# A change to a kernel

A Trainium2 kernel in Tile for eight cores. Each change is traced through the code before it is run; then its result is given, and at the end why.

## The inputs

From the reference program:

~~~python
D_MODEL = 2048
BATCH = 1
SEQ = 256
DEPTH = 1
D_PLE = 256
D_MIX = D_MODEL
POOL_WIDTH = D_MIX // 2
POOL_GROUPS = 4
POOL_GC = POOL_WIDTH // POOL_GROUPS
POOL_WINDOWS = (2, 4, 8, 16)
ATTN_HEADS = 8
HEAD_DIM = 128
ATTN_WIDTH = ATTN_HEADS * HEAD_DIM
IDX_HEADS = 16
IDX_DIM = 64
TOPK_MAX = 256
N_BUCKETS = 32
MAX_DISTANCE = 128
D_FF = 5632
CONV_WIDTH = 3
Q_BLOCK = 128
EPS = 1e-6
IN_SIZES = (POOL_WIDTH, ATTN_WIDTH, ATTN_WIDTH, ATTN_WIDTH,
            IDX_HEADS * IDX_DIM, IDX_DIM, IDX_HEADS)
D_IN = sum(IN_SIZES)
kernel_name = "hymba_pool_dsa_convffn_ple"
_drawn_inputs = setup_float32
def setup_float32(seed: int = 0) -> dict:
    key = jax.random.key(0)
    ks = jax.random.split(key, 20)
    f32 = jnp.float32
    nrm = lambda k, shape, scale: jax.random.normal(k, shape, f32) * scale
    return {
        "x": nrm(ks[0], (BATCH, SEQ, D_MODEL), 1.0),
        "p": nrm(ks[1], (DEPTH, BATCH, SEQ, D_PLE), 1.0),
        "g_mix": 1.0 + nrm(ks[2], (DEPTH, D_MODEL), 0.02),
        "w_in": nrm(ks[3], (DEPTH, D_MODEL, D_IN), D_MODEL ** -0.5),
        "w_pool": nrm(ks[4], (DEPTH, POOL_GROUPS, POOL_GC, POOL_GC), POOL_GC ** -0.5),
        "pool_scale": 1.0 + nrm(ks[5], (DEPTH, POOL_WIDTH), 0.02),
        "rel_bias": nrm(ks[6], (N_BUCKETS, ATTN_HEADS), 0.5),
        "w_out": nrm(ks[7], (DEPTH, D_MIX, D_MODEL), D_MIX ** -0.5),
        "g_ffn": 1.0 + nrm(ks[8], (DEPTH, D_MODEL), 0.02),
        "w_up": nrm(ks[9], (DEPTH, D_MODEL, 2 * D_FF), D_MODEL ** -0.5),
        "conv_w": 1.0 / CONV_WIDTH + nrm(ks[10], (DEPTH, CONV_WIDTH, 2 * D_FF), 0.2),
        "conv_b": nrm(ks[11], (DEPTH, 2 * D_FF), 0.01),
        "w_down": nrm(ks[12], (DEPTH, D_FF, D_MODEL), D_FF ** -0.5),
        "g_ple": 1.0 + nrm(ks[13], (DEPTH, D_MODEL), 0.02),
        "w_ple_gate": nrm(ks[14], (DEPTH, D_MODEL, D_MODEL), D_MODEL ** -0.5),
        "w_ple_proj": nrm(ks[15], (DEPTH, D_PLE, D_MODEL), D_PLE ** -0.5),
        "g_final": 1.0 + nrm(ks[16], (D_MODEL,), 0.02),
    }
def setup_float32(seed=0):
    import zlib
    import numpy as np
    out = dict(_drawn_inputs(seed))
    spreads = {}
    factors = {'g_mix': 2.865,
     'pool_scale': 5.534,
     'g_ffn': 8.0,
     'conv_b': 22.703,
     'g_ple': 64.0,
     'g_final': 8.433}
    for name, (base, spread) in spreads.items():
        noise = np.random.default_rng([zlib.crc32(name.encode()), seed]).standard_normal(out[name].shape)
        drawn = base * np.exp(spread * noise) if base else spread * noise
        out[name] = __import__('jax').numpy.asarray(drawn.astype(out[name].dtype))
    for name, factor in factors.items():
        out[name] = (out[name] * factor).astype(out[name].dtype)
    return out
def setup_inputs():
    return {k: jnp.asarray(v).astype(jnp.bfloat16) for k, v in setup_float32(0).items()}
~~~

## The kernel

This version passes the check below.

~~~python
import math
import numpy as np
import concourse.bass as bass
from concourse import mybir
BF = mybir.dt.bfloat16
FH = mybir.dt.float16
F32 = mybir.dt.float32
AF = mybir.ActivationFunctionType
ALU = mybir.AluOpType
AX = mybir.AxisListType
C = ("core_a", "core_b", "hbm")
G = [list(range(8))]
NEG = -1e30
SENT = -3e38
EPS = 1e-6
def input_shard_spec():
    return {
        "w_pool": (None, ("core_a", "core_b"), None, "hbm"),
        "pool_scale": (None, C),
        "rel_bias": (None, C),
        "w_out": (None, None, C),
        "g_ffn": (None, C),
        "w_down": (None, None, C),
        "g_ple": (None, C),
        "w_ple_gate": (None, None, C),
        "w_ple_proj": (None, None, C),
        "g_final": (C,),
    }
def _t5_bucket(n):
    n = np.maximum(n, 0)
    nf = np.maximum(n, 1).astype(np.float32)
    large = 16 + (np.log(nf / np.float32(16)) / np.float32(math.log(8.0)) * np.float32(16)).astype(np.int32)
    large = np.minimum(large, 31)
    return np.where(n < 16, n, large)
def _bf(a):
    import ml_dtypes
    return np.ascontiguousarray(a.astype(np.float32).astype(ml_dtypes.bfloat16))
def _consts():
    ident = np.eye(128)
    m = np.arange(128)
    e = (m[:, None] % 32 == np.arange(32)[None, :]).astype(np.float32)
    hs = np.zeros((128, 132))
    for h in range(16):
        hs[64 + h, 0:128] = m // 32 == h // 4
        hs[h, 128 + h % 4] = 1.0
    j = np.arange(512)
    dist = 255 - j
    onehot = np.zeros((128, 512))
    b = _t5_bucket(dist)
    for jj in range(511):
        if dist[jj] >= 0:
            onehot[b[jj], jj] = 1.0
        else:
            onehot[32, jj] = 1.0
    shared = np.concatenate([ident, e, onehot, hs], axis=1)
    cm = np.zeros((8, 32, 256))
    s = np.arange(256)
    for r in range(8):
        for a in range(2):
            for p in range(16):
                q = a * 128 + r * 16 + p
                cm[r, a * 16 + p] = np.where(s <= q, -s * 2.0 ** -100, -1e32)
    band = np.zeros((4, 256, 256))
    for g, w in enumerate((2, 4, 8, 16)):
        for t in range(256):
            lo = max(t + 1 - w, 0)
            band[g, lo:t + 1, t] = 1.0 / (t + 1 - lo)
            band[g, t, t] -= 1.0
    return _bf(shared), _bf(cm), _bf(band)
def kernel(tc, ins, outs):
    nc = tc.nc
    import contextlib
    with contextlib.ExitStack() as st:
        sb = st.enter_context(tc.sbuf_pool(name="sb", bufs=1))
        psA = st.enter_context(tc.psum_pool(name="psA", bufs=4))
        psB = st.enter_context(tc.psum_pool(name="psB", bufs=1))
        E = mybir.EngineType
        with tc.manual_schedule(engines={E.PE, E.Activation, E.DVE, E.SP}):
            _body(tc, nc, ins, outs, sb, psA, psB)
def _body(tc, nc, ins, outs, sb, psA, psB):
    c_sh, c_cm, c_band = _consts()
    d_sh = nc.inline_tensor(c_sh, name="c_sh")
    d_cm = nc.inline_tensor(c_cm, name="c_cm")
    d_band = nc.inline_tensor(c_band, name="c_band")
    def T(shape, dt, name, tag=None):
        return sb.tile(shape, dt, name=name, tag=tag or name)
    def mm(out, lhsT, rhs, start, stop):
        return nc.tensor.matmul(out, lhsT=lhsT, rhs=rhs, start=start, stop=stop)
    class Block:
        def __init__(self, stream, outs):
            self.ctx = tc.collective(replica_groups=G, shared_outs=outs, sems=len(outs), stream=stream)
            self.cc = self.ctx.__enter__()
            self.left = list(self.cc.sems)
        def __call__(self, dst, src, pat, kind="repeat", **sizes):
            r = self.left.pop(0)
            n = self.cc.remote_dma_broadcast_einops(dst, src, remote_sem=r, sizes=sizes or None, **{kind: pat})
            self.cc.wait_inc(r, n, acquire=[dst])
            if not self.left:
                self.ctx.__exit__(None, None, None)
            return self.cc.last_trigger
    chain = []
    def bulk(out, in_, depth=4, after=None):
        i = nc.sync.dma_start(out=out, in_=in_)
        deps = [chain[-depth]] if len(chain) >= depth else []
        for d in deps + ([after] if after is not None else []):
            tc.add_manual_dep(i.ins, d.ins.name, mybir.DependencyInfo(
                mybir.DependencyClass.Sync, mybir.DependencyReason.DATA), reason="pace")
        chain.append(i)
        return i
    def parts(t, src, n=2, after=None):
        s = 16 // n
        for i in range(n):
            bulk(t[:, s * i:s * i + s], src[:, s * i:s * i + s], after=after if i == 0 else None)
    xtok = T([128, 2, 2048], BF, "xtok", "big0")
    x2d = ins["x"][0].rearrange("(a p) c -> p a c", p=128)
    rows = T([16, 128], BF, "rows")
    rows2 = T([16, 128], BF, "rows2")
    csh = T([128, 804], BF, "csh")
    rel1 = T([32, 1], BF, "rel1")
    nc.scalar.dma_start(out=csh[:, 0:160], in_=d_sh[:, 0:160])
    nc.scalar.dma_start(out=rows[0:16], in_=ins["g_mix"][0].rearrange("(k p) -> k p", p=128))
    nc.scalar.dma_start(out=rel1[:], in_=ins["rel_bias"][:, :])
    for j in range(4):
        nc.sync.dma_start(out=xtok[:, :, 512 * j:512 * j + 512], in_=x2d[:, :, 512 * j:512 * j + 512])
    pid = nc.sync.partition_id()
    pid_a = nc.scalar.partition_id()
    ident = csh[:, 0:128]
    esel = csh[:, 128:160]
    onehot = csh[0:33, 160:672]
    blk = csh[64:80, 672:800].rearrange("h (j n) -> h j n", j=4)
    hsel = csh[0:16, 800:804]
    win = ins["w_in"][0].rearrange("(k p) c -> p k c", p=128)
    wqi = T([128, 8, 256], BF, "wqi", "h0")
    src = win[:, bass.ds((pid_a % 2) * 8, 8), bass.ds((pid_a // 2) * 256 + 4096, 256)]
    for i in range(2):
        nc.scalar.dma_start(out=wqi[:, 4 * i:4 * i + 4], in_=src[:, 4 * i:4 * i + 4])
    nc.sync.dma_start(out=csh[0:80, 160:804], in_=d_sh[0:80, 160:804])
    wki = T([128, 16, 80], BF, "wki", "wki")
    for i in range(2):
        bulk(wki[:, 8 * i:8 * i + 8], win[:, 8 * i:8 * i + 8, 5120:5200])
    cm = T([32, 256], BF, "cm")
    nc.sync.dma_start(out=cm[:], in_=d_cm[bass.ds(pid, 1)].rearrange("r p s -> (r p) s"))
    wrm = T([128, 256], BF, "wrm", "frow")
    nc.vector.memset(wrm[:], 1.0)
    nc.gpsimd.memset(rows2[:], 0.0)
    ones_f = T([128, 128], F32, "ones_f")
    nc.vector.memset(ones_f[:], 1.0)
    junk = T([128, 2], F32, "junk")
    nc.scalar.copy(junk[:], ones_f[:, 0:2])
    ones_b = T([128, 1], BF, "ones_b")
    nc.vector.memset(ones_b[:], 1.0)
    mhalf = T([128, 2], F32, "mhalf")
    nc.vector.memset(mhalf[:], -0.5)
    relf = T([33, 128], BF, "relf")
    nc.vector.memset(relf[32:33], NEG)
    uts = [T([128, 258], F32, f"u{i}") for i in range(4)]
    for i in range(4):
        nc.gpsimd.memset(uts[i][:, 0:2], 0.0)
    swap = T([64, 64], F32, "swap")
    for h in range(2):
        nc.gpsimd.tensor_copy(swap[:, 32 * h:32 * h + 32], ident[0:64, 32 - 32 * h:64 - 32 * h])
    pid_g = nc.gpsimd.partition_id()
    nc.gpsimd.dma_start(out=rows2[0:2], in_=ins["g_ffn"][0].rearrange("(k p) -> k p", p=128))
    nc.gpsimd.dma_start(out=rows2[2:4], in_=ins["g_ple"][0].rearrange("(k p) -> k p", p=128))
    nc.gpsimd.dma_start(out=rows2[4:5], in_=ins["pool_scale"][:, :])
    crow = T([4, 2, 704], BF, "crow")
    for gv in range(2):
        nc.gpsimd.dma_start(out=crow[0:3, gv], in_=ins["conv_w"][0][:, bass.ds(pid_g * 704 + gv * 5632, 704)])
        nc.gpsimd.dma_start(out=crow[3:4, gv], in_=ins["conv_b"][:, bass.ds(pid_g * 704 + gv * 5632, 704)])
    ps_wrm = psB.tile([128, 256], F32, name="ps_wrm", tag="small")
    def warm(n):
        for _ in range(n):
            mm(ps_wrm[:], wrm[:, 0:128], wrm[:], True, True)
    warm(12)
    wrm2 = T([128, 1], F32, "wrm2")
    gps = psB.tile([128, 16], BF, name="gps", tag="lg")
    gcol = T([128, 16], F32, "gcol")
    gcol2 = T([128, 16], F32, "gcol2")
    gffn = lambda b: gcol2[:, b:1 + b]
    gple = lambda b: gcol2[:, 2 + b:3 + b]
    pscale = gcol2[:, 4:5]
    def rstd_from(ss_ap, name):
        ms = T([128, 2], F32, name + "_ms")
        nc.vector.tensor_scalar(out=ms[:], in0=ss_ap, scalar1=1.0 / 2048, scalar2=EPS, op0=ALU.mult, op1=ALU.add)
        r = T([128, 2], F32, name)
        nc.gpsimd.tensor_tensor(out=r[:], in0=ms[:], in1=mhalf[:], op=ALU.pow)
        return r
    def diag(r, name, act=False):
        dg = T([128, 2, 128], F32, name + "_dg")
        for a in range(2):
            if act:
                nc.scalar.activation(dg[:, a], ident, AF.Copy, scale=r[:, a:a + 1])
            else:
                nc.vector.tensor_scalar(out=dg[:, a], in0=ident, scalar1=r[:, a:a + 1], scalar2=None, op0=ALU.mult)
        return dg
    def bcast_row(dg, name):
        ps = psB.tile([128, 256], F32, name=name + "_ps", tag="small")
        mm(ps[:], ones_f[:], dg[:].rearrange("p a t -> p (a t)"), True, True)
        o = T([128, 256], F32, name)
        nc.vector.tensor_copy(o[:], ps[:])
        return o
    hT = T([128, 16, 256], FH, "hT", "big1")
    sqj = T([128, 4, 1024], BF, "sqj", "big2")
    ss4 = T([128, 2, 2], F32, "ss4")
    for j in range(4):
        ps_t4 = psA.tile([128, 4, 256], BF, name="ps_t4", tag="mm")
        for i in range(4):
            for a in range(2):
                k = 4 * j + i
                nc.tensor.transpose(ps_t4[:, i, 128 * a:128 * a + 128], xtok[:, a, 128 * k:128 * k + 128], ident)
        if j == 0:
            nc.tensor.transpose(gps[:], rows[0:16], ident[0:16, 0:16])
            nc.vector.tensor_copy(gcol[:], gps[:])
        nd = 2
        nc.vector.tensor_tensor(out=hT[:, 4 * j:4 * j + nd], in0=ps_t4[:, 0:nd],
                                in1=gcol[:, 4 * j:4 * j + nd].unsqueeze(2).to_broadcast([128, nd, 256]), op=ALU.mult)
        for i in range(nd, 4):
            nc.scalar.activation(hT[:, 4 * j + i], ps_t4[:, i], AF.Copy, scale=gcol[:, 4 * j + i:4 * j + i + 1])
    nc.vector.tensor_copy(relf[0:32], rel1[:].to_broadcast([32, 128]))
    def square(a, hh, eng):
        xs = xtok[:, a, 1024 * hh:1024 * hh + 1024]
        if eng == "act":
            nc.scalar.activation(sqj[:, 2 * a + hh], xs, AF.Square, accum_out=ss4[:, a, hh:hh + 1])
        else:
            nc.vector.scalar_tensor_tensor(out=sqj[:, 2 * a + hh], in0=xs, scalar=1.0, in1=xs, op0=ALU.mult, op1=ALU.mult,
                                           accum_out=ss4[:, a, hh:hh + 1])
    ps_qi = [psB.tile([128, 256], F32, name=f"ps_qi{cb}", tag=f"acc{cb}") for cb in range(2)]
    warm(5)
    pid_t = nc.tensor.partition_id()
    pid_v = nc.vector.partition_id()
    hown = hT[:, bass.ds((pid_t % 2) * 8, 8), :]
    for k in range(8):
        for cb in range(2):
            t_qi = mm(ps_qi[cb][:], wqi[:, k, 128 * cb:128 * cb + 128], hown[:, k], k == 0, k == 7)
    square(0, 0, "act")
    square(1, 0, "dve")
    qiS = T([128, 8, 2, 2, 16], FH, "qiS")
    nc.vector.tensor_copy(qiS[:, :, 0].rearrange("f s a p -> f a s p"), ps_qi[0][:].rearrange("f (a s p) -> f a s p", a=2, s=8))
    nc.scalar.copy(qiS[:, :, 1].rearrange("f s a p -> f a s p"), ps_qi[1][:].rearrange("f (a s p) -> f a s p", a=2, s=8))
    qi2 = T([128, 8, 2, 32], FH, "qi2")
    msk = T([128, 2, 256], BF, "msk")
    poolT = T([128, 8, 256], BF, "poolT", "pt")
    attT = T([128, 8, 256], BF, "attT", "h4")
    ex1 = Block("a", [qi2[:], msk[:], poolT[:], attT[:]])
    ex1(qi2[:].rearrange("f r c n -> f r (c n)"), qiS[:].rearrange("f s c a p -> f (s c a p)"),
             "R f (S n) -> S f R n", "rearrange", n=64)
    square(0, 1, "act")
    square(1, 1, "dve")
    ss1 = T([128, 2], F32, "ss1")
    wq = T([128, 16, 128], BF, "wq", "h1")
    wk = T([128, 16, 128], BF, "wk", "h2")
    wv = T([128, 16, 128], BF, "wv", "h3")
    wu = T([128, 16, 256], BF, "wu", "big3")
    src = win[:, :, bass.ds((pid // 2) * 256, 256)]
    bulk(wu[:, 0:4], src[:, 0:4])
    bulk(wu[:, 4:8], src[:, 4:8])
    bulk(wu[:, 8:12], src[:, 8:12], after=t_qi)
    bulk(wu[:, 12:16], src[:, 12:16])
    parts(wk, win[:, :, bass.ds(pid * 128 + 2048, 128)], 4)
    ps_ki = psA.tile([80, 256], F32, name="ps_ki", tag="mm")
    for k in range(16):
        mm(ps_ki[:], wki[:, k], hT[:, k], k == 0, k == 15)
    ps_f = psB.tile([128, 512], F32, name="ps_f", tag="lg")
    mm(ps_f[:], relf[:], onehot, True, True)
    frow = T([128, 511], BF, "frow")
    kiT = T([128, 256], FH, "kiT")
    wsel2 = T([16, 4, 2, 16], FH, "wsel2")
    nc.scalar.activation(kiT[64:128], ps_ki[0:64], AF.Copy, scale=1.0 / 32)
    nc.vector.tensor_tensor(out=ss1[:], in0=ss4[:, :, 0], in1=ss4[:, :, 1], op=ALU.add)
    r1 = rstd_from(ss1[:], "r1")
    dg1 = diag(r1, "r1", act=True)
    nc.scalar.copy(frow[:], ps_f[:, 0:511])
    fdram = nc.dram_tensor("fdram", [66048], BF)
    nc.sync.dma_start(out=fdram[0:128 * 511].rearrange("(p j) -> p j", p=128), in_=frow[:])
    parts(wq, win[:, :, bass.ds(pid * 128 + 1024, 128)], 4)
    bias = T([128, 2, 256], BF, "bias")
    for a in range(2):
        off = 255 - 128 * a
        src = fdram[off:off + 510 * 128].rearrange("(p j) -> p j", j=510)[:, 0:256]
        nc.sync.dma_start(out=bias[:, a], in_=src)
    band = T([128, 2, 256], BF, "band")
    bulk(band[:], d_band[bass.ds(pid // 2, 1)].rearrange("g (a p) t -> p (g a) t", p=128))
    wpl = T([128, 2, 128], BF, "wpl")
    bulk(wpl[:], ins["w_pool"][0, 0].rearrange("(a p) d -> p a d", p=128))
    parts(wv, win[:, :, bass.ds(pid * 128 + 3072, 128)], 4)
    xot = T([128, 2, 256], BF, "xot")
    nc.vector.tensor_scalar(out=kiT[0:64], in0=ps_ki[0:64], scalar1=1.0 / 32, scalar2=None, op0=ALU.mult)
    wrow = ps_ki[64:80].rearrange("h (a s p) -> h a s p", a=2, s=8)[:, :, bass.ds(pid_v, 1), :].rearrange("h a s p -> h s a p")
    nc.vector.tensor_tensor(out=wsel2[:].rearrange("h j a p -> h j a p"), in0=wrow.to_broadcast([16, 4, 2, 16]),
                            in1=blk.rearrange("h j (a p) -> h j a p", a=2), op=ALU.mult)
    qi = T([128, 2, 4, 32], FH, "qi")
    qv = qi2[:].rearrange("f (j h) c n -> f h c j n", h=2)
    nc.vector.tensor_tensor(out=qi[:], in0=qv[:, 0], in1=qv[:, 1], op=ALU.add)
    warm(6)
    nc.scalar.copy(wrm2[:], ps_wrm[:, 0:1])
    ps_w = psB.tile([128, 4], F32, name="ps_w", tag="acc1")
    mm(ps_w[:], wsel2[:].rearrange("h j a p -> h (j a p)"), hsel, True, True)
    ew = T([128, 4, 32], FH, "ew")
    nc.vector.tensor_tensor(out=ew[:], in0=esel.unsqueeze(1).to_broadcast([128, 4, 32]),
                            in1=ps_w[:].unsqueeze(2).to_broadcast([128, 4, 32]), op=ALU.mult)
    rl_t = T([128, 4, 256], FH, "rl_t")
    ps_sc = psB.tile([32, 256], F32, name="ps_sc", tag="acc0")
    mm(ps_sc[:], ident[0:32, 0:32], cm[:], True, False)
    pss = []
    for cb in range(2):
        for par in range(2):
            ps_d = psA.tile([128, 256], F32, name="ps_d", tag="mm")
            mm(ps_d[:], qi[64 * par:64 * par + 64, cb].rearrange("f j n -> f (j n)"), kiT[64 * par:64 * par + 64], True, True)
            pss.append(ps_d)
    for g in range(4):
        if g == 1:
            nc.vector.tensor_scalar(out=rl_t[:, g], in0=pss[g][:], scalar1=0.0, scalar2=None, op0=ALU.max)
        else:
            nc.scalar.activation(rl_t[:, g], pss[g][:], AF.Relu)
    r1B = bcast_row(dg1, "r1B")
    for g in (0, 1, 2, 3):
        mm(ps_sc[:], ew[:, g], rl_t[:, g], False, g == 3)
    def proj(w, name, k0, k1, ps=None):
        if ps is None:
            ps = psA.tile([128, 256], F32, name="ps_" + name, tag="mm")
        for k in range(k0, k1):
            mm(ps[:], w[:, k], hT[:, k], k == 0, k == 15)
        return ps
    sc = T([64, 128], F32, "sc")
    scw = T([64, 128], F32, "scw")
    for h in range(2):
        nc.vector.tensor_tensor(out=sc[32 * h:32 * h + 32], in0=ps_sc[:, 128 * h:128 * h + 128],
                                in1=r1B[0:32, 128 * h:128 * h + 128], op=ALU.mult)
    srt = T([64, 64], F32, "srt")
    for i in range(8):
        src = scw if i else sc
        nc.vector.max(srt[:, 8 * i:8 * i + 8], src[:])
        if i < 7:
            t_msk = nc.vector.match_replace(out=scw[:], in_to_replace=srt[:, 8 * i:8 * i + 8], in_values=src[:], imm_value=SENT)
    ps_sw = psB.tile([64, 64], F32, name="ps_sw", tag="acc1")
    ps_u = [psA.tile([128, 256], F32, name="ps_u", tag="mm") for _ in range(2)]
    def u_part(a, k0, k1):
        for k in range(k0, k1):
            mm(ps_u[a][:], hT[:, k, 128 * a:128 * a + 128], wu[:, k], k == 0, k == 15)
    ut = T([128, 2, 256], BF, "ut")
    for a in range(2):
        u_part(a, 0, 16)
        nc.scalar.activation(ut[:, a], ps_u[a][:], AF.Copy, scale=r1[:, a:a + 1])
    ps_k = proj(wk, "k", 0, 13)
    mm(ps_sw[:], swap[:], srt[:], True, True)
    proj(wk, "k", 13, 16, ps_k)
    kTr = T([128, 256], F32, "kTr")
    nc.scalar.copy(kTr[:], ps_k[:])
    kT = T([128, 256], BF, "kT")
    qT = T([128, 256], BF, "qT")
    ps_q = proj(wq, "q", 0, 16)
    nc.scalar.activation(junk[:], mhalf[:], AF.Exp)
    srm = T([64, 64], F32, "srm")
    nc.vector.tensor_tensor(out=srm[:], in0=srt[:], in1=ps_sw[:, ::-1], op=ALU.max)
    thr = T([64, 1], F32, "thr")
    nc.vector.tensor_reduce(out=thr[:], in_=srm[:], axis=AX.X, op=ALU.min)
    mk = T([32, 256], BF, "mk")
    for h in range(2):
        nc.vector.tensor_scalar(out=mk[:, 128 * h:128 * h + 128], in0=sc[32 * h:32 * h + 32],
                                scalar1=thr[32 * h:32 * h + 32, 0:1], scalar2=NEG, op0=ALU.is_lt, op1=ALU.mult)
    ex1(msk[:], mk[:], "R (a p) f -> S (R p) a f", a=2, p=16)
    bulk(xot[:], x2d[:, :, bass.ds(pid * 256, 256)], after=t_msk)
    wo = T([128, 16, 256], BF, "wo")
    wo_src = ins["w_out"][0].rearrange("(k p) c -> p k c", p=128)
    for k in (0, 4, 8, 12):
        bulk(wo[:, k:k + 4], wo_src[:, k:k + 4])
    nc.vector.tensor_tensor(out=kT[:], in0=kTr[:], in1=r1B[:], op=ALU.mult)
    nc.vector.scalar_tensor_tensor(out=qT[:], in0=ps_q[:], scalar=128.0 ** -0.5, in1=r1B[:], op0=ALU.mult, op1=ALU.mult)
    plT = T([128, 2, 256], BF, "plT")
    ps_p = [psA.tile([128, 256], F32, name="ps_p", tag="mm") for _ in range(2)]
    for cb in range(2):
        for a in range(2):
            mm(ps_p[cb][:], ut[:, a, 128 * cb:128 * cb + 128], band[:, a], a == 0, a == 1)
        nc.scalar.copy(plT[:, cb], ps_p[cb][:])
    ps_l = [psB.tile([128, 256], F32, name=f"ps_l{a}", tag=("lg", "acc0")[a]) for a in range(2)]
    for a in range(2):
        n = 128 + 128 * a
        mm(ps_l[a][:, 0:n], qT[:, 128 * a:128 * a + 128], kT[:, 0:n], True, False)
        mm(ps_l[a][:, 0:n], ident, bias[:, a, 0:n], False, False)
    for a in range(2):
        n = 128 + 128 * a
        mm(ps_l[a][:, 0:n], ident, msk[:, a, 0:n], False, True)
    g2ps = psB.tile([128, 16], BF, name="g2ps", tag="small")
    nc.tensor.transpose(g2ps[:], rows2[:], ident[0:16, 0:16])
    nc.vector.tensor_copy(gcol2[:], g2ps[:])
    P = T([128, 2, 256], BF, "P")
    nmx = T([128, 2], F32, "nmx")
    ssum = T([128, 2], F32, "ssum")
    rinv = T([128, 2], F32, "rinv")
    for a in range(2):
        n = 128 + 128 * a
        nc.vector.reduce_max(nmx[:, a:a + 1], ps_l[a][:, 0:n], axis=AX.X, negate=True)
        nc.scalar.activation(P[:, a, 0:n], ps_l[a][:, 0:n], AF.Exp, bias=nmx[:, a:a + 1], accum_out=ssum[:, a:a + 1])
    for a in range(2):
        n = 128 + 128 * a
        nc.vector.reciprocal(rinv[:, a:a + 1], ssum[:, a:a + 1])
        nc.vector.tensor_scalar(out=P[:, a, 0:n], in0=P[:, a, 0:n], scalar1=rinv[:, a:a + 1], scalar2=None, op0=ALU.mult)
    vt = T([128, 2, 128], BF, "vt")
    ps_v = [psA.tile([128, 128], F32, name="ps_v", tag="mm") for _ in range(2)]
    for k in range(16):
        mm(ps_v[0][:], hT[:, k, 0:128], wv[:, k], k == 0, k == 15)
    ps_y = psA.tile([128, 256], F32, name="ps_y", tag="mm")
    for cb in range(2):
        mm(ps_y[:], wpl[:, cb], plT[:, cb], cb == 0, cb == 1)
    yT = T([128, 256], BF, "yT")
    nc.scalar.activation(yT[:], ps_y[:], AF.Copy, scale=pscale)
    ex1(poolT[:], yT[:], "R p f -> S p R f")
    nc.scalar.activation(vt[:, 0], ps_v[0][:], AF.Copy, scale=r1[:, 0:1])
    for k in range(16):
        mm(ps_v[1][:], hT[:, k, 128:256], wv[:, k], k == 0, k == 15)
    nc.vector.tensor_scalar(out=vt[:, 1], in0=ps_v[1][:], scalar1=r1[:, 1:2], scalar2=None, op0=ALU.mult)
    PT = T([128, 2, 256], BF, "PT")
    ps_t = psB.tile([128, 3, 128], BF, name="ps_t", tag="small")
    nc.tensor.transpose(ps_t[:, 0], P[:, 0, 0:128], ident)
    nc.tensor.transpose(ps_t[:, 1], P[:, 1, 0:128], ident)
    nc.tensor.transpose(ps_t[:, 2], P[:, 1, 128:256], ident)
    nc.vector.tensor_copy(PT[:, 0], ps_t[:, 0:2].rearrange("p a t -> p (a t)"))
    nc.scalar.copy(PT[:, 1, 128:256], ps_t[:, 2])
    ps_o = psA.tile([128, 256], F32, name="ps_o", tag="mm")
    mm(ps_o[:], vt[:, 0], PT[:, 0], True, False)
    t_att = mm(ps_o[:, 128:256], vt[:, 1], PT[:, 1, 128:256], False, True)
    aT = T([128, 256], BF, "aT")
    nc.vector.tensor_copy(aT[:], ps_o[:])
    ex1(attT[:], aT[:], "R p f -> S p R f")
    ps_xo = psA.tile([128, 2, 256], BF, name="ps_xo", tag="mm")
    for b in range(2):
        for a in range(2):
            nc.tensor.transpose(ps_xo[:, b, 128 * a:128 * a + 128], xot[:, a, 128 * b:128 * b + 128], ident)
    nc.scalar.activation(junk[:], mhalf[:], AF.Silu)
    xown = T([128, 2, 256], BF, "xown")
    nc.scalar.copy(xown[:], ps_xo[:])
    xog = T([128, 2, 256], F32, "xog")
    for b in range(2):
        nc.scalar.activation(xog[:, b], ps_xo[:, b], AF.Copy, scale=gffn(b))
    x1 = T([128, 2, 256], F32, "x1")
    x1g = T([128, 2, 256], BF, "x1g")
    sq1 = T([128, 2, 256], BF, "sq1")
    x1a = T([128, 2, 8, 256], BF, "x1a", "big2")
    sall2 = T([128, 8, 2], F32, "sall2")
    ex2 = Block("x", [x1a[:, 0], x1a[:, 1], sall2[:]])
    ps_x = [psB.tile([128, 256], F32, name=f"ps_x{b}", tag=f"acc{b}") for b in range(2)]
    for b in range(2):
        for r in range(8):
            mm(ps_x[b][:], wo[:, r, 128 * b:128 * b + 128], poolT[:, r], r == 0, False)
    for b in range(2):
        for r in range(8):
            mm(ps_x[b][:], wo[:, 8 + r, 128 * b:128 * b + 128], attT[:, r], False, r == 7)
        nc.vector.scalar_tensor_tensor(out=x1g[:, b], in0=ps_x[b][:], scalar=gffn(b), in1=xog[:, b], op0=ALU.mult, op1=ALU.add)
        ex2(x1a[:, b], x1g[:, b], "R p f -> S p R f")
        t_x1 = nc.vector.tensor_tensor(out=x1[:, b], in0=ps_x[b][:], in1=xown[:, b], op=ALU.add)
        nc.scalar.activation(sq1[:, b], x1[:, b], AF.Square)
    def local_stats(sq, name):
        ps = psB.tile([128, 2], F32, name=name + "_ps", tag="small")
        for a in range(2):
            for b in range(2):
                mm(ps[:, a:a + 1], sq[:, b, 128 * a:128 * a + 128], ones_b[:], b == 0, b == 1)
        s = T([128, 2], F32, name + "_s")
        nc.vector.tensor_copy(s[:], ps[:])
        return s
    trig = []
    def gather_stats(ex, sall, s, name):
        trig.append(ex(sall[:], s[:], "R p f -> S p R f"))
        tot = T([128, 2], F32, name + "_tot")
        nc.vector.reduce_sum(tot[:], sall[:].rearrange("p r f -> p f r"), axis=AX.X)
        return rstd_from(tot[:], name)
    r2 = gather_stats(ex2, sall2, local_stats(sq1, "r2"), "r2")
    dg2 = diag(r2, "r2")
    t_r2 = trig[-1]
    hloc = T([128, 6, 256], BF, "hloc")
    hall = [T([128, 8, 256], BF, f"hall{i}", f"h{i}") for i in range(5)]
    htail = T([64, 8, 256], BF, "htail", "pt")
    wup = T([128, 2, 8, 2, 704], BF, "wup")
    wup_src = ins["w_up"][0].rearrange("(r b p) c -> p b r c", p=128, b=2)
    wup_n = []
    def wup_load(b, gv, c0, c1):
        for i in range(2):
            gate_on = {1: t_att, 4: t_x1}.get(len(wup_n))
            wup_n.append(0)
            bulk(wup[:, b, 4 * i:4 * i + 4, gv, c0:c1],
                 wup_src[:, b, 4 * i:4 * i + 4, bass.ds(pid * 704 + gv * 5632 + c0, c1 - c0)], after=gate_on)
    for b in range(2):
        for gv in range(2):
            wup_load(b, gv, 0, 256)
    for gv in range(2):
        for b in range(2):
            wup_load(b, gv, 256, 704)
    ptok = T([128, 2, 256], BF, "ptok")
    bulk(ptok[:], ins["p"][0, 0].rearrange("(a p) c -> p a c", p=128))
    wpr = T([128, 2, 256], BF, "wpr")
    bulk(wpr[:], ins["w_ple_proj"][0].rearrange("(k p) c -> p k c", p=128))
    wdn = T([128, 5, 8, 256], BF, "wdn")
    wdt = T([64, 8, 256], BF, "wdt")
    wd_src = ins["w_down"][0].rearrange("(r m) c -> m r c", m=704)
    for b in range(5):
        for hh in range(2):
            bulk(wdn[:, b, 4 * hh:4 * hh + 4], wd_src[128 * b:128 * b + 128, 4 * hh:4 * hh + 4])
    bulk(wdt[:], wd_src[640:704])
    gfin = T([128, 256], BF, "gfin")
    bulk(gfin[:], ins["g_final"][None, :].to_broadcast([128, 256]))
    wg = T([128, 16, 256], BF, "wg", "big3")
    parts(wg, ins["w_ple_gate"][0].rearrange("(k p) c -> p k c", p=128), 4)
    wtl = T([128, 2, 8, 2, 64], BF, "wtl", "wki")
    tc.hold_ready_signals(G, t_r2.ins, stream="h")
    ex3 = Block("h", [h[:] for h in hall] + [htail[:]])
    ps_dn = [psB.tile([128, 256], F32, name=f"ps_dn{b}", tag=f"acc{b}") for b in range(2)]
    def up_w(u, b, r):
        if u < 10:
            return wup[:, b, r, u % 2, 128 * (u // 2):128 * (u // 2) + 128]
        return wtl[:, b, r].rearrange("p g c -> p (g c)")
    ups = {}
    def up_half(u, b):
        if b == 0:
            ups[u] = psA.tile([128, 256], F32, name="ps_up", tag="mm")
        for r in range(8):
            mm(ups[u][:], up_w(u, b, r), x1a[:, b, r], b == 0 and r == 0, b == 1 and r == 7)
    res = {}
    ORDER = (0, 1, 2, 3, 4, 6, 8, 5, 7, 9, 10)
    wcol = lambda u, j: cwt[:, (u % 2) * 5 + u // 2 if u < 10 else 10, j:j + 1]
    accs = {}
    def post_a(u):
        uu = uts[ORDER.index(u) % 4]
        nc.vector.tensor_tensor(out=uu[:, 2:258], in0=ups[u][:], in1=r2B[:], op=ALU.mult)
        a = sb.tile([128, 256], F32, name="a", tag="a", bufs=4)
        nc.scalar.activation(a[:], uu[:, 2:258], AF.Identity, bias=wcol(u, 3), scale=wcol(u, 2))
        accs[u] = a
    def post_b(u):
        uu, a = uts[ORDER.index(u) % 4], accs[u]
        stt = lambda o, i, sc_, i2: nc.vector.scalar_tensor_tensor(out=o, in0=i, scalar=sc_, in1=i2, op0=ALU.mult, op1=ALU.add)
        stt(a[:], uu[:, 1:257], wcol(u, 1), a[:])
        if u < 10:
            stt(a[:], uu[:, 0:256], wcol(u, 0), a[:])
            if u % 2 == 0:
                sg = sb.tile([128, 256], BF, name="sg", tag="sg", bufs=4)
                nc.scalar.activation(sg[:], a[:], AF.Silu)
                res[u] = sg
            else:
                hb = u // 2
                nc.vector.tensor_tensor(out=hloc[:, hb], in0=res[u - 1][:], in1=a[:], op=ALU.mult)
                trig.append(ex3(hall[hb][:], hloc[:, hb], "R p f -> S p R f"))
        else:
            sg = sb.tile([128, 256], BF, name="sg", tag="sg", bufs=4)
            vsh = T([64, 256], F32, "vsh", "frow")
            stt(a[0:64], uu[0:64, 0:256], cwt[0:64, 10, 0:1], a[0:64])
            nc.scalar.activation(sg[0:64], a[0:64], AF.Silu)
            stt(vsh[:], uu[64:128, 0:256], cwt[64:128, 10, 0:1], a[64:128])
            nc.vector.tensor_tensor(out=hloc[0:64, 5], in0=sg[0:64], in1=vsh[:], op=ALU.mult)
            trig.append(ex3(htail[:], hloc[0:64, 5], "R p f -> S p R f"))
    def post(u):
        post_a(u)
        if u > 0:
            post_b(ORDER[ORDER.index(u) - 1])
    ple = T([128, 2, 256], F32, "ple", "rl_t")
    pT = T([128, 2, 256], BF, "pT", "qiS")
    def p_feat():
        ps_pt = psB.tile([128, 2, 256], BF, name="ps_pt", tag="small")
        for k in range(2):
            for a in range(2):
                nc.tensor.transpose(ps_pt[:, k, 128 * a:128 * a + 128], ptok[:, a, 128 * k:128 * k + 128], ident)
        nc.scalar.copy(pT[:], ps_pt[:])
    def ple_tok():
        for a in range(2):
            ps_e = psB.tile([128, 256], F32, name="ps_e", tag=("small", "lg")[a])
            for k in range(2):
                mm(ps_e[:], pT[:, k, 128 * a:128 * a + 128], wpr[:, k], k == 0, k == 1)
            nc.scalar.copy(ple[:, a], ps_e[:])
    for u in range(4):
        up_half(u, 0)
    ctail = T([4, 2, 64], BF, "ctail")
    nc.scalar.copy(ctail[:], crow[:, :, 640:704])
    ps_c = psB.tile([128, 11, 4], BF, name="ps_c", tag="lg")
    for gv in range(2):
        for b in range(5):
            nc.tensor.transpose(ps_c[:, gv * 5 + b], crow[:, gv, 128 * b:128 * b + 128], ident[0:4, 0:4])
    nc.tensor.transpose(ps_c[:, 10], ctail[:].rearrange("j g c -> j (g c)"), ident[0:4, 0:4])
    cwt = T([128, 11, 4], F32, "cwt")
    nc.scalar.copy(cwt[:], ps_c[:])
    up_half(0, 1)
    r2B = bcast_row(dg2, "r2B")
    post(0)
    for u in range(1, 4):
        up_half(u, 1)
        post(u)
    x1gp = T([128, 2, 256], F32, "x1gp", "crow")
    for u in ORDER[4:]:
        up_half(u, 0)
        up_half(u, 1)
        post(u)
        if u == 7:
            nc.vector.tensor_copy(wtl[:], wup[:, :, :, :, 640:704])
        if u == 5:
            p_feat()
        if u == 7:
            ple_tok()
        if u == 4:
            for b in range(2):
                nc.scalar.activation(x1gp[:, b], x1[:, b], AF.Copy, scale=gple(b))
    post_b(10)
    nc.scalar.activation(junk[:], mhalf[:], AF.Sigmoid)
    x2 = T([128, 2, 256], F32, "x2")
    x2g = T([128, 2, 256], BF, "x2g", "kTr")
    sq2 = T([128, 2, 256], BF, "sq2", "qTr")
    x2a = T([128, 2, 8, 256], BF, "x2a", "big0")
    sall3 = T([128, 8, 2], F32, "sall3")
    tc.hold_ready_signals(G, trig[-1].ins, stream="y")
    ex4 = Block("y", [x2a[:, 0], x2a[:, 1], sall3[:]])
    def dn(b, hb):
        for r in range(8):
            if hb < 5:
                mm(ps_dn[b][:], wdn[:, hb, r, 128 * b:128 * b + 128], hall[hb][:, r], hb == 0 and r == 0, False)
            else:
                mm(ps_dn[b][:], wdt[:, r, 128 * b:128 * b + 128], htail[:, r], False, r == 7)
    def dn_out(b):
        nc.vector.scalar_tensor_tensor(out=x2g[:, b], in0=ps_dn[b][:], scalar=gple(b), in1=x1gp[:, b], op0=ALU.mult, op1=ALU.add)
        ex4(x2a[:, b], x2g[:, b], "R p f -> S p R f")
        nc.vector.tensor_tensor(out=x2[:, b], in0=ps_dn[b][:], in1=x1[:, b], op=ALU.add)
        nc.scalar.activation(sq2[:, b], x2[:, b], AF.Square)
    dn(0, 0)
    dn(1, 0)
    for b, hb in [(0, 1), (0, 2), (0, 3), (1, 1), (0, 4), (0, 5)]:
        dn(b, hb)
    dn_out(0)
    for b, hb in [(1, 2), (1, 3), (1, 4), (1, 5)]:
        dn(b, hb)
    dn_out(1)
    identf = T([128, 128], F32, "identf")
    nc.gpsimd.tensor_copy(identf[:], ident)
    x2t = T([128, 2, 256], F32, "x2t", "xog")
    ps_x2 = psB.tile([128, 2, 256], F32, name="ps_x2", tag="lg")
    def x2_tok(b):
        for a in range(2):
            nc.tensor.transpose(ps_x2[:, a, 128 * b:128 * b + 128], x2[:, b, 128 * a:128 * a + 128], identf[:])
    x3g = T([128, 2, 256], BF, "x3g", "ut")
    s3 = T([128, 2], F32, "s3")
    ps_g = [psA.tile([128, 256], F32, name="ps_g", tag="mm") for _ in range(2)]
    def gate(a, b):
        for r in range(8):
            mm(ps_g[a][:], x2a[:, b, r, 128 * a:128 * a + 128], wg[:, 2 * r + b], b == 0 and r == 0, b == 1 and r == 7)
    x2_tok(0)
    gate(0, 0)
    s2 = local_stats(sq2, "r3")
    x2_tok(1)
    nc.scalar.copy(x2t[:], ps_x2[:])
    gate(1, 0)
    r3 = gather_stats(ex4, sall3, s2, "r3")
    gate(0, 1)
    gate(1, 1)
    gt = [T([128, 256], F32, f"gt{a}", ("P", "plT")[a]) for a in range(2)]
    x3 = [T([128, 256], F32, f"x3{a}", ("PT", "sc")[a]) for a in range(2)]
    oall = T([128, 2, 8, 256], BF, "oall", "big1")
    sall4 = T([128, 8, 2], F32, "sall4")
    tc.hold_ready_signals(G, trig[-1].ins, stream="o")
    ex5 = Block("o", [oall[:, 0], sall4[:], oall[:, 1]])
    for a in range(2):
        nc.scalar.activation(gt[a][:], ps_g[a][:], AF.Sigmoid, scale=r3[:, a:a + 1])
    for a in range(2):
        nc.vector.tensor_tensor(out=gt[a][:], in0=gt[a][:], in1=ple[:, a], op=ALU.mult)
        nc.vector.tensor_tensor(out=x3[a][:], in0=gt[a][:], in1=x2t[:, a], op=ALU.add)
        jk = sb.tile([128, 256], BF, name="jk", tag="jk", bufs=2)
        nc.scalar.activation(jk[:], x3[a][:], AF.Square, accum_out=s3[:, a:a + 1])
        nc.vector.tensor_tensor(out=x3g[:, a], in0=x3[a][:], in1=gfin[:], op=ALU.mult)
        if a == 0:
            ex5(oall[:, 0], x3g[:, 0], "R p f -> S p R f")
    r4 = gather_stats(ex5, sall4, s3, "r4")
    ex5(oall[:, 1], x3g[:, 1], "R p f -> S p R f")
    ofin = T([128, 2, 8, 256], BF, "ofin", "big2")
    o2d = outs[0][0].rearrange("(a p) (r f) -> p a r f", p=128, r=8)
    for a in range(2):
        for hh in range(2):
            o, i = ofin[:, a, 4 * hh:4 * hh + 4], oall[:, a, 4 * hh:4 * hh + 4]
            nc.vector.tensor_scalar(out=o, in0=i, scalar1=r4[:, a:a + 1], scalar2=None, op0=ALU.mult)
            nc.sync.dma_start(out=o2d[:, a, 4 * hh:4 * hh + 4], in_=o)
~~~

## The check

Each version is built for the chip and then run in the instruction-level simulator with its race detector on. The run must end, and the outputs must be finite and agree with the reference within bounds. A version can fail by a data race, a semaphore race, a deadlock, NaN or inf, wrong values, a read of memory that it has not written, or a refusal by the build. The simulator fills memory that was never written with NaN and refuses most reads of bytes that still belong to an earlier tile. Tile gives a tile its slot at its first write; tiles of one tag take their slots in the order in which the code first writes them, while other ready work may be reordered; a deadlock over slots is found when the kernel is built.

## Change 1, to the kernel above

~~~diff
--- before.py
+++ after.py
@@ -119,11 +119,15 @@
     rel1 = T([32, 1], BF, "rel1")
     nc.scalar.dma_start(out=csh[:, 0:160], in_=d_sh[:, 0:160])
     nc.scalar.dma_start(out=rows[0:16], in_=ins["g_mix"][0].rearrange("(k p) -> k p", p=128))
-    nc.scalar.dma_start(out=rel1[:], in_=ins["rel_bias"][:, :])
     for j in range(4):
         nc.sync.dma_start(out=xtok[:, :, 512 * j:512 * j + 512], in_=x2d[:, :, 512 * j:512 * j + 512])
     pid = nc.sync.partition_id()
+    mhalf = T([128, 2], F32, "mhalf")
+    nc.vector.memset(mhalf[:], -0.5)
+    junk = T([128, 2], F32, "junk")
+    nc.scalar.copy(junk[:], mhalf[:])
     pid_a = nc.scalar.partition_id()
+    pid_t = nc.tensor.partition_id()
     ident = csh[:, 0:128]
     esel = csh[:, 128:160]
     onehot = csh[0:33, 160:672]
@@ -134,10 +138,11 @@
     src = win[:, bass.ds((pid_a % 2) * 8, 8), bass.ds((pid_a // 2) * 256 + 4096, 256)]
     for i in range(2):
         nc.scalar.dma_start(out=wqi[:, 4 * i:4 * i + 4], in_=src[:, 4 * i:4 * i + 4])
-    nc.sync.dma_start(out=csh[0:80, 160:804], in_=d_sh[0:80, 160:804])
     wki = T([128, 16, 80], BF, "wki", "wki")
     for i in range(2):
         bulk(wki[:, 8 * i:8 * i + 8], win[:, 8 * i:8 * i + 8, 5120:5200])
+    nc.sync.dma_start(out=csh[0:80, 160:804], in_=d_sh[0:80, 160:804])
+    nc.sync.dma_start(out=rel1[:], in_=ins["rel_bias"][:, :])
     cm = T([32, 256], BF, "cm")
     nc.sync.dma_start(out=cm[:], in_=d_cm[bass.ds(pid, 1)].rearrange("r p s -> (r p) s"))
     wrm = T([128, 256], BF, "wrm", "frow")
@@ -145,12 +150,9 @@
     nc.gpsimd.memset(rows2[:], 0.0)
     ones_f = T([128, 128], F32, "ones_f")
     nc.vector.memset(ones_f[:], 1.0)
-    junk = T([128, 2], F32, "junk")
-    nc.scalar.copy(junk[:], ones_f[:, 0:2])
     ones_b = T([128, 1], BF, "ones_b")
     nc.vector.memset(ones_b[:], 1.0)
-    mhalf = T([128, 2], F32, "mhalf")
-    nc.vector.memset(mhalf[:], -0.5)
+    pid_v = nc.vector.partition_id()
     relf = T([33, 128], BF, "relf")
     nc.vector.memset(relf[32:33], NEG)
     uts = [T([128, 258], F32, f"u{i}") for i in range(4)]
@@ -216,7 +218,6 @@
                                 in1=gcol[:, 4 * j:4 * j + nd].unsqueeze(2).to_broadcast([128, nd, 256]), op=ALU.mult)
         for i in range(nd, 4):
             nc.scalar.activation(hT[:, 4 * j + i], ps_t4[:, i], AF.Copy, scale=gcol[:, 4 * j + i:4 * j + i + 1])
-    nc.vector.tensor_copy(relf[0:32], rel1[:].to_broadcast([32, 128]))
     def square(a, hh, eng):
         xs = xtok[:, a, 1024 * hh:1024 * hh + 1024]
         if eng == "act":
@@ -226,14 +227,16 @@
                                            accum_out=ss4[:, a, hh:hh + 1])
     ps_qi = [psB.tile([128, 256], F32, name=f"ps_qi{cb}", tag=f"acc{cb}") for cb in range(2)]
     warm(5)
-    pid_t = nc.tensor.partition_id()
-    pid_v = nc.vector.partition_id()
+    for hh in range(2):
+        square(0, hh, "act")
+        square(1, hh, "dve")
     hown = hT[:, bass.ds((pid_t % 2) * 8, 8), :]
     for k in range(8):
         for cb in range(2):
             t_qi = mm(ps_qi[cb][:], wqi[:, k, 128 * cb:128 * cb + 128], hown[:, k], k == 0, k == 7)
-    square(0, 0, "act")
-    square(1, 0, "dve")
+    ss1 = T([128, 2], F32, "ss1")
+    nc.vector.tensor_tensor(out=ss1[:], in0=ss4[:, :, 0], in1=ss4[:, :, 1], op=ALU.add)
+    r1 = rstd_from(ss1[:], "r1")
     qiS = T([128, 8, 2, 2, 16], FH, "qiS")
     nc.vector.tensor_copy(qiS[:, :, 0].rearrange("f s a p -> f a s p"), ps_qi[0][:].rearrange("f (a s p) -> f a s p", a=2, s=8))
     nc.scalar.copy(qiS[:, :, 1].rearrange("f s a p -> f a s p"), ps_qi[1][:].rearrange("f (a s p) -> f a s p", a=2, s=8))
@@ -244,9 +247,8 @@
     ex1 = Block("a", [qi2[:], msk[:], poolT[:], attT[:]])
     ex1(qi2[:].rearrange("f r c n -> f r (c n)"), qiS[:].rearrange("f s c a p -> f (s c a p)"),
              "R f (S n) -> S f R n", "rearrange", n=64)
-    square(0, 1, "act")
-    square(1, 1, "dve")
-    ss1 = T([128, 2], F32, "ss1")
+    dg1 = diag(r1, "r1", act=True)
+    nc.vector.tensor_copy(relf[0:32], rel1[:].to_broadcast([32, 128]))
     wq = T([128, 16, 128], BF, "wq", "h1")
     wk = T([128, 16, 128], BF, "wk", "h2")
     wv = T([128, 16, 128], BF, "wv", "h3")
@@ -263,36 +265,20 @@
     ps_f = psB.tile([128, 512], F32, name="ps_f", tag="lg")
     mm(ps_f[:], relf[:], onehot, True, True)
     frow = T([128, 511], BF, "frow")
-    kiT = T([128, 256], FH, "kiT")
+    kiT = [T([64 + 64 * i, 256], FH, f"kiT{i}") for i in range(2)]
+    r1B_ps = psB.tile([128, 256], F32, name="r1B_ps", tag="small")
+    mm(r1B_ps[:], ones_f[:], dg1[:].rearrange("p a t -> p (a t)"), True, True)
+    r1B = T([128, 256], F32, "r1B")
     wsel2 = T([16, 4, 2, 16], FH, "wsel2")
-    nc.scalar.activation(kiT[64:128], ps_ki[0:64], AF.Copy, scale=1.0 / 32)
-    nc.vector.tensor_tensor(out=ss1[:], in0=ss4[:, :, 0], in1=ss4[:, :, 1], op=ALU.add)
-    r1 = rstd_from(ss1[:], "r1")
-    dg1 = diag(r1, "r1", act=True)
-    nc.scalar.copy(frow[:], ps_f[:, 0:511])
-    fdram = nc.dram_tensor("fdram", [66048], BF)
-    nc.sync.dma_start(out=fdram[0:128 * 511].rearrange("(p j) -> p j", p=128), in_=frow[:])
-    parts(wq, win[:, :, bass.ds(pid * 128 + 1024, 128)], 4)
-    bias = T([128, 2, 256], BF, "bias")
-    for a in range(2):
-        off = 255 - 128 * a
-        src = fdram[off:off + 510 * 128].rearrange("(p j) -> p j", j=510)[:, 0:256]
-        nc.sync.dma_start(out=bias[:, a], in_=src)
-    band = T([128, 2, 256], BF, "band")
-    bulk(band[:], d_band[bass.ds(pid // 2, 1)].rearrange("g (a p) t -> p (g a) t", p=128))
-    wpl = T([128, 2, 128], BF, "wpl")
-    bulk(wpl[:], ins["w_pool"][0, 0].rearrange("(a p) d -> p a d", p=128))
-    parts(wv, win[:, :, bass.ds(pid * 128 + 3072, 128)], 4)
-    xot = T([128, 2, 256], BF, "xot")
-    nc.vector.tensor_scalar(out=kiT[0:64], in0=ps_ki[0:64], scalar1=1.0 / 32, scalar2=None, op0=ALU.mult)
+    nc.scalar.activation(kiT[1][64:128], ps_ki[0:64], AF.Copy, scale=1.0 / 32)
+    nc.scalar.copy(r1B[:], r1B_ps[:])
+    nc.vector.tensor_scalar(out=kiT[0][0:64], in0=ps_ki[0:64], scalar1=1.0 / 32, scalar2=None, op0=ALU.mult)
+    qi = T([128, 2, 4, 32], FH, "qi")
+    qv = qi2[:].rearrange("f (j h) c n -> f h c j n", h=2)
+    nc.vector.tensor_tensor(out=qi[:], in0=qv[:, 0], in1=qv[:, 1], op=ALU.add)
     wrow = ps_ki[64:80].rearrange("h (a s p) -> h a s p", a=2, s=8)[:, :, bass.ds(pid_v, 1), :].rearrange("h a s p -> h s a p")
     nc.vector.tensor_tensor(out=wsel2[:].rearrange("h j a p -> h j a p"), in0=wrow.to_broadcast([16, 4, 2, 16]),
                             in1=blk.rearrange("h j (a p) -> h j a p", a=2), op=ALU.mult)
-    qi = T([128, 2, 4, 32], FH, "qi")
-    qv = qi2[:].rearrange("f (j h) c n -> f h c j n", h=2)
-    nc.vector.tensor_tensor(out=qi[:], in0=qv[:, 0], in1=qv[:, 1], op=ALU.add)
-    warm(6)
-    nc.scalar.copy(wrm2[:], ps_wrm[:, 0:1])
     ps_w = psB.tile([128, 4], F32, name="ps_w", tag="acc1")
     mm(ps_w[:], wsel2[:].rearrange("h j a p -> h (j a p)"), hsel, True, True)
     ew = T([128, 4, 32], FH, "ew")
@@ -305,14 +291,13 @@
     for cb in range(2):
         for par in range(2):
             ps_d = psA.tile([128, 256], F32, name="ps_d", tag="mm")
-            mm(ps_d[:], qi[64 * par:64 * par + 64, cb].rearrange("f j n -> f (j n)"), kiT[64 * par:64 * par + 64], True, True)
+            mm(ps_d[:], qi[64 * par:64 * par + 64, cb].rearrange("f j n -> f (j n)"), kiT[par][64 * par:64 * par + 64], True, True)
             pss.append(ps_d)
     for g in range(4):
         if g == 1:
             nc.vector.tensor_scalar(out=rl_t[:, g], in0=pss[g][:], scalar1=0.0, scalar2=None, op0=ALU.max)
         else:
             nc.scalar.activation(rl_t[:, g], pss[g][:], AF.Relu)
-    r1B = bcast_row(dg1, "r1B")
     for g in (0, 1, 2, 3):
         mm(ps_sc[:], ew[:, g], rl_t[:, g], False, g == 3)
     def proj(w, name, k0, k1, ps=None):
@@ -321,6 +306,22 @@
         for k in range(k0, k1):
             mm(ps[:], w[:, k], hT[:, k], k == 0, k == 15)
         return ps
+    nc.scalar.copy(wrm2[:], ps_wrm[:, 0:1])
+    nc.scalar.copy(frow[:], ps_f[:, 0:511])
+    fdram = nc.dram_tensor("fdram", [66048], BF)
+    nc.sync.dma_start(out=fdram[0:128 * 511].rearrange("(p j) -> p j", p=128), in_=frow[:])
+    parts(wq, win[:, :, bass.ds(pid * 128 + 1024, 128)], 4)
+    bias = T([128, 2, 256], BF, "bias")
+    for a in range(2):
+        off = 255 - 128 * a
+        src = fdram[off:off + 510 * 128].rearrange("(p j) -> p j", j=510)[:, 0:256]
+        nc.sync.dma_start(out=bias[:, a], in_=src)
+    band = T([128, 2, 256], BF, "band")
+    bulk(band[:], d_band[bass.ds(pid // 2, 1)].rearrange("g (a p) t -> p (g a) t", p=128))
+    wpl = T([128, 2, 128], BF, "wpl")
+    bulk(wpl[:], ins["w_pool"][0, 0].rearrange("(a p) d -> p a d", p=128))
+    parts(wv, win[:, :, bass.ds(pid * 128 + 3072, 128)], 4)
+    xot = T([128, 2, 256], BF, "xot")
     sc = T([64, 128], F32, "sc")
     scw = T([64, 128], F32, "scw")
     for h in range(2):
@@ -341,9 +342,9 @@
     for a in range(2):
         u_part(a, 0, 16)
         nc.scalar.activation(ut[:, a], ps_u[a][:], AF.Copy, scale=r1[:, a:a + 1])
-    ps_k = proj(wk, "k", 0, 13)
+    ps_k = proj(wk, "k", 0, 10)
     mm(ps_sw[:], swap[:], srt[:], True, True)
-    proj(wk, "k", 13, 16, ps_k)
+    proj(wk, "k", 10, 16, ps_k)
     kTr = T([128, 256], F32, "kTr")
     nc.scalar.copy(kTr[:], ps_k[:])
     kT = T([128, 256], BF, "kT")
@@ -383,6 +384,12 @@
     g2ps = psB.tile([128, 16], BF, name="g2ps", tag="small")
     nc.tensor.transpose(g2ps[:], rows2[:], ident[0:16, 0:16])
     nc.vector.tensor_copy(gcol2[:], g2ps[:])
+    ps_y = psA.tile([128, 256], F32, name="ps_y", tag="mm")
+    for cb in range(2):
+        mm(ps_y[:], wpl[:, cb], plT[:, cb], cb == 0, cb == 1)
+    yT = T([128, 256], BF, "yT")
+    nc.scalar.activation(yT[:], ps_y[:], AF.Copy, scale=pscale)
+    ex1(poolT[:], yT[:], "R p f -> S p R f")
     P = T([128, 2, 256], BF, "P")
     nmx = T([128, 2], F32, "nmx")
     ssum = T([128, 2], F32, "ssum")
@@ -399,16 +406,9 @@
     ps_v = [psA.tile([128, 128], F32, name="ps_v", tag="mm") for _ in range(2)]
     for k in range(16):
         mm(ps_v[0][:], hT[:, k, 0:128], wv[:, k], k == 0, k == 15)
-    ps_y = psA.tile([128, 256], F32, name="ps_y", tag="mm")
-    for cb in range(2):
-        mm(ps_y[:], wpl[:, cb], plT[:, cb], cb == 0, cb == 1)
-    yT = T([128, 256], BF, "yT")
-    nc.scalar.activation(yT[:], ps_y[:], AF.Copy, scale=pscale)
-    ex1(poolT[:], yT[:], "R p f -> S p R f")
     nc.scalar.activation(vt[:, 0], ps_v[0][:], AF.Copy, scale=r1[:, 0:1])
-    for k in range(16):
-        mm(ps_v[1][:], hT[:, k, 128:256], wv[:, k], k == 0, k == 15)
-    nc.vector.tensor_scalar(out=vt[:, 1], in0=ps_v[1][:], scalar1=r1[:, 1:2], scalar2=None, op0=ALU.mult)
+    for k in range(8):
+        mm(ps_v[1][:], hT[:, k, 128:256], wv[:, k], k == 0, False)
     PT = T([128, 2, 256], BF, "PT")
     ps_t = psB.tile([128, 3, 128], BF, name="ps_t", tag="small")
     nc.tensor.transpose(ps_t[:, 0], P[:, 0, 0:128], ident)
@@ -416,6 +416,9 @@
     nc.tensor.transpose(ps_t[:, 2], P[:, 1, 128:256], ident)
     nc.vector.tensor_copy(PT[:, 0], ps_t[:, 0:2].rearrange("p a t -> p (a t)"))
     nc.scalar.copy(PT[:, 1, 128:256], ps_t[:, 2])
+    for k in range(8, 16):
+        mm(ps_v[1][:], hT[:, k, 128:256], wv[:, k], False, k == 15)
+    nc.vector.tensor_scalar(out=vt[:, 1], in0=ps_v[1][:], scalar1=r1[:, 1:2], scalar2=None, op0=ALU.mult)
     ps_o = psA.tile([128, 256], F32, name="ps_o", tag="mm")
     mm(ps_o[:], vt[:, 0], PT[:, 0], True, False)
     t_att = mm(ps_o[:, 128:256], vt[:, 1], PT[:, 1, 128:256], False, True)
~~~

### Trace

**Step 1. Hunks in order.**
1. The `rel1` load moves from the scalar queue to sync. `mhalf`, `junk` and the `junk` copy move up, and the copy's source becomes `mhalf[:]`. `pid_t` moves up.
2. The `csh[0:80, 160:804]` load now follows the `wki` loads, and `rel1` follows it.
3. The old `junk` and `mhalf` lines go. `pid_v` moves up.
4. The `relf[0:32]` copy leaves the hT loop's tail.
5. All four `square` calls now precede the qi matmuls. `ss1` and `r1` precede the `qiS` copies.
6. `dg1` and the `relf` copy come after the first `ex1` call.
7. `kiT` becomes two tiles. `r1B_ps` (psB, tag "small") and `r1B` are built here by hand. `warm(6)` goes. The `wrm2` copy and the frow/fdram/bias/band/wpl/wv block leave this place.
8. `ps_d` reads `kiT[par]`, and `bcast_row(dg1, "r1B")` goes.
9. The `wrm2` copy, the frow block and the loads reappear after `proj`.
10. The `ps_k` split changes from 13/3 to 10/6.
11. `ps_y`, `yT` and the poolT exchange move ahead of softmax.
12. `ps_v[1]` is accumulated in two runs of 8, with the `ps_t` transposes between them.

**Step 2. Does `junk` read written bytes?** `nc.vector.memset(mhalf[:], -0.5)` fills [128,2], and `nc.scalar.copy(junk[:], mhalf[:])` follows with the same shape. The later readers `pow`, Exp, Silu and Sigmoid see the same tile, so the move is harmless.

**Step 3. `rel1`, `relf` and `csh`.** The sync load of `rel1` [32,1] precedes `nc.vector.tensor_copy(relf[0:32], rel1[:].to_broadcast([32, 128]))`, which precedes `mm(ps_f[:], relf[:], onehot, True, True)`. Row 32 comes from the NEG memset. `onehot`, `blk` and `hsel` lie in columns 160:804 and are first read at `ps_f`, `wsel2` and `ps_w`, all after the load in the code. Tile tracks these reads through the tiles, so the change of queue loses no order.

**Step 4. Squares and `r1`.** For hh = 0 and 1, ACT writes `ss4[:,0,hh]` and DVE writes `ss4[:,1,hh]`. All four columns exist before `ss1` adds `ss4[:,:,0]` and `ss4[:,:,1]`. `rstd_from` then runs on DVE and on gpsimd `pow` from SBUF only. `dg1` follows with `scale=r1[:, a:a+1]`. Nothing is read early.

**Step 5. The split `kiT`.** Tile 0 has 64 partitions and is written whole from `ps_ki[0:64]`. Tile 1 has 128 partitions, of which 64:128 are written. For par = 0 the read is `kiT[0][0:64]`, and for par = 1 it is `kiT[1][64:128]`. Both start at the same partition as `qi[64*par:...]`. The unwritten half of tile 1 is never read.

**Step 6. Tag "small", the one-slot bank.** `psB` has `bufs=1`. Its tiles by first write are `ps_wrm` (at `warm(12)`), then `r1B_ps`, then `g2ps`. Which accesses must finish before `r1B_ps` gets the slot? Those of `ps_wrm` are the matmuls of `warm(12)` and `warm(5)`, plus `nc.scalar.copy(wrm2[:], ps_wrm[:, 0:1])`. A tile's release depends on all its accessors, so that copy is among them.

In the old code the copy stood after `warm(6)` and ahead of `r1B = bcast_row(dg1, "r1B")`, so the slot was free by then. In the new code the ACT order from `dg1` onward is:
- the two `dg1` activations;
- `nc.scalar.activation(kiT[1][64:128], ps_ki[0:64], ...)`;
- `nc.scalar.copy(r1B[:], r1B_ps[:])`;
- the Relus for g = 0, 2 and 3;
- `nc.scalar.copy(wrm2[:], ps_wrm[:, 0:1])`.

The PE order is the `ps_ki` group, `ps_f`, `mm(r1B_ps[:], ones_f[:], ...)`, `ps_w`, `ps_sc`, then the four `ps_d`.

The waits are then these. `mm(r1B_ps...)` needs the "small" slot, so it needs the `wrm2` copy. The `wrm2` copy stands behind the `r1B` copy on ACT. The `r1B` copy reads `r1B_ps`, so it needs `mm(r1B_ps...)`. That is a cycle.

**Step 7. Can the cycle be broken?** One question is whether ACT may run the `wrm2` copy early, since its only data need is the warm matmuls. The kernel opens `tc.manual_schedule(engines={E.PE, E.Activation, E.DVE, E.SP})`, which names both engines in the cycle. Read plainly, those engines keep the order written, so ACT does not lift the copy over the `r1B` copy or the Relus. The body of `manual_schedule` is not printed, and this reading is the one uncertain link.

A second question is whether another slot exists. The "mm" tag has four banks and "small", "lg", "acc0" and "acc1" have one each. The skill's PSUM page gives eight 2 KiB banks per partition, so all eight are assigned and "small" has exactly one.

A third question is whether `ps_wrm` could be released before its last reader. The release counts every accessor, including one traced later. The slot is therefore held until the copy runs, and the copy never reads another tile's bytes.

The Relus form a second loop on the same edge. They need `ps_d`, which stands behind `mm(r1B_ps...)` on PE. Even without the `r1B` copy on ACT, the `wrm2` copy would still be stuck behind them.

**Step 8. The "mm" and "lg" tags.** Four `ps_t4`, then `ps_ki`, then four `ps_d`: the fourth `ps_d` takes the slot of `ps_ki`. The readers of `ps_ki` are the two `kiT` copies and `wsel2`. None of them needs that `ps_d`, so the slot frees. In "lg", `ps_f` follows `gps`, and the `frow` copy reads it before `ps_l[0]` is written. Neither tag adds a loop.

**Step 9. The moved frow block.** `wrm` and `frow` share tag "frow". `wrm` is last read by `warm(5)`, well before the `frow` copy. `fdram` is still written before `bias` is read, and `bias` is first read at `ps_l`. The pacing chain keeps its order: wu, wk, wq, band, wpl, wv, xot.

**Step 10. `ps_y` and `ps_v`.** `pscale` is `gcol2[:, 4:5]`, copied from `g2ps` just above the moved block, and `plT` is written earlier. The exchange order in `ex1` stays qi2, msk, poolT, attT. `ps_v[1]` starts at k = 0 and stops at k = 15. The transposes between the runs write `ps_t` in the "small" bank, so their clearing of written bits does not reach the bank of `ps_v[1]`. The 10/6 split of `ps_k` covers k = 0 to 15 once each.

**Step 11. Weighing.** Operand shapes, written bytes and accumulation groups hold up. The one fault is the "small" slot: `r1B_ps` is first written before the last read of `ps_wrm`, and that read sits on ACT behind work that needs `r1B_ps`. With the order fixed on PE and ACT, the cycle is met on every run, and a slot deadlock of this kind is expected to be found at the build. What would spare it is a scheduler free to hoist the `wrm2` copy. The forecast is a deadlock.

Verdict before the run: it deadlocks (chance of passing: 10 in 100).

### Result

The version deadlocked.

~~~text
concourse.bass_interp.DeadlockException: Deadlock detected!
Tile r1B_ps_321 (needed by I-322, InstMatmult from kernel.py::88) is waiting for a slot of tag 'small' of pool 'psB' (bufs=1); all of that tag's slots are held by ps_wrm_168.
If the tiles on a line above must be live at the same time, raise bufs= for their tag or give some of them another tag.
Core 0, ins I-326, InstTensorCopy from kernel.py::274 deadlocked waiting for instruction I-322, InstMatmult from kernel.py::88 to complete in instruction I-326
Core 0, ins I-332, InstMatmult from kernel.py::88 deadlocked waiting for instruction I-322, InstMatmult from kernel.py::88 to start in instruction I-332
Core 0, ins I-334, InstTensorTensor from kernel.py::285 deadlocked waiting for instruction I-332, InstMatmult from kernel.py::88 to complete in instruction I-334
Core 0, ins I-337, InstMatmult from kernel.py::88 deadlocked waiting for instruction I-332, InstMatmult from kernel.py::88 to start in instruction I-337
Core 0, ins I-346, InstActivation from kernel.py::300 deadlocked waiting for instruction I-339, InstMatmult from kernel.py::88 to complete in instruction I-346
Core 0, ins I-346, InstActivation from kernel.py::300 deadlocked waiting for instruction I-326, InstTensorCopy from concourse/kernels
~~~

## Trying a fix

Step 6 found this fault: I-322, the matmul into `r1B_ps`, waits for tag 'small' (bufs=1), held by `ps_wrm_168`, whose last reader is the late `wrm2` copy. That copy must precede `nc.scalar.copy(r1B[:], r1B_ps[:])`, likely I-326, on ACT. The message's last line is cut.

~~~diff
--- before.py
+++ after.py
@@ -267,4 +267,5 @@
     frow = T([128, 511], BF, "frow")
     kiT = [T([64 + 64 * i, 256], FH, f"kiT{i}") for i in range(2)]
+    nc.scalar.copy(wrm2[:], ps_wrm[:, 0:1])
     r1B_ps = psB.tile([128, 256], F32, name="r1B_ps", tag="small")
     mm(r1B_ps[:], ones_f[:], dg1[:].rearrange("p a t -> p (a t)"), True, True)
@@ -307,5 +308,4 @@
             mm(ps[:], w[:, k], hT[:, k], k == 0, k == 15)
         return ps
-    nc.scalar.copy(wrm2[:], ps_wrm[:, 0:1])
     nc.scalar.copy(frow[:], ps_f[:, 0:511])
     fdram = nc.dram_tensor("fdram", [66048], BF)
~~~

The `wrm2` copy now follows the `dg1` activations on ACT and needs only `warm(5)`, which PE issues before the qi matmuls. It frees the slot before `r1B_ps` is written, so both the `r1B` copy and the Relus can proceed. No tile or byte is added. The four "mm" slots and the single "lg", "acc0" and "acc1" slots also free in written order. A fault hidden elsewhere in the large reorder remains the main risk, and it looks small. Chance of passing: 90 in 100.

The patched version passed the check.

The run confirms that the earlier `wrm2` copy frees the slot and that the rest of change 1 passes with it; no hunk was tested alone, and the patched version was not run on a chip. The patch cures the fault for the check. It gives up only the late place of that one copy. Directly after `warm(5)`, the last write of `ps_wrm`, is another place to mend.

## Why change 1 failed

A tile gives up its slot only after all its accessors, and a one-slot tag admits its next tile no sooner. The message prints the wait and `bufs=1`; the single slot is in the code of `psB`. Before change 1 the `wrm2` copy stood ahead of `r1B = bcast_row(dg1, "r1B")` in program order, which protected the same pair. Change 1 put it on ACT behind the `r1B` copy, which needs the matmul that waits for the slot.

On a chip. The build stops while the instructions are being ordered, so no program exists and nothing reaches a chip.

The trace in hindsight. Step 6 decided it, and its cycle holds. Its list of the "small" tiles, "`ps_wrm` (at `warm(12)`), then `r1B_ps`, then `g2ps`", stops early, since `ps_t`, `r2_ps`, `r2B_ps`, `ps_pt`, `ps_e` for a = 0 and `r3_ps` use the tag later. The cycle does not depend on them.

Step 7's doubt, whether ACT might lift the copy under `manual_schedule`, rested on unprinted behaviour; the deadlock settles that it did not. The patched version passes with the copy written earlier, which agrees with that reading.

To carry over. When a change under `manual_schedule` moves an access of a tile, or the first write of the next tile that takes its slot, check that every access of the earlier tile can finish without waiting for that first write, either directly or through the order of instructions on any engine.
